# A change to a kernel

A Trainium2 kernel in raw Bass for eight cores. Each change is traced through the code before it is run; then its result is given, and at the end why.

## The inputs

From the reference program:

~~~python
D_MODEL = 1024
BATCH = 1
SEQ = 1024
DEPTH = 1
CONV_CH = D_MODEL
CONV_WIDTH = 31
HEAD_DIM = 128
HEADS_PER_GROUP = 4
ATTN_GROUPS = ((128, 1), (512, 4), (2048, 16))
N_GROUPS = len(ATTN_GROUPS)
N_ATTN_HEADS = HEADS_PER_GROUP * N_GROUPS
ATTN_WIDTH = N_ATTN_HEADS * HEAD_DIM
ATTN_OUT_WIDTH = HEADS_PER_GROUP * HEAD_DIM
BLOCK = 128
D_FF = 2816
EPS = 1e-6
IN_WIDTH = 2 * CONV_CH + 3 * ATTN_WIDTH + 2 * D_MODEL
kernel_name = "hybrid_conformer_dilated_attn_block"
_drawn_inputs = setup_inputs
def setup_inputs(seed: int = 0) -> dict:
    key = jax.random.key(seed)
    ks = jax.random.split(key, 24)
    def w(k, shape, fan_in):
        return jax.random.normal(k, shape, jnp.float32) * (fan_in ** -0.5)
    def gain(k, shape):
        return 1.0 + 0.02 * jax.random.normal(k, shape, jnp.float32)
    def small(k, shape):
        return 0.02 * jax.random.normal(k, shape, jnp.float32)
    Lr = DEPTH
    return {
        "x": jax.random.normal(ks[0], (BATCH, SEQ, D_MODEL), jnp.float32),
        "ffn1_norm": gain(ks[1], (Lr, D_MODEL)),
        "ffn1_w_gate": w(ks[2], (Lr, D_MODEL, D_FF), D_MODEL),
        "ffn1_w_up": w(ks[3], (Lr, D_MODEL, D_FF), D_MODEL),
        "ffn1_w_down": w(ks[4], (Lr, D_FF, D_MODEL), D_FF),
        "mix_norm": gain(ks[5], (Lr, D_MODEL)),
        "w_in": w(ks[6], (Lr, D_MODEL, IN_WIDTH), D_MODEL),
        "conv_dw_kernel": w(ks[7], (Lr, CONV_WIDTH, CONV_CH), CONV_WIDTH),
        "conv_dw_bias": small(ks[8], (Lr, CONV_CH)),
        "conv_ln_gain": gain(ks[9], (Lr, CONV_CH)),
        "conv_ln_bias": small(ks[10], (Lr, CONV_CH)),
        "conv_w_out": w(ks[11], (Lr, CONV_CH, D_MODEL), CONV_CH),
        "attn_w_out": w(ks[12], (Lr, ATTN_OUT_WIDTH, D_MODEL), ATTN_OUT_WIDTH),
        "w_o": w(ks[13], (Lr, D_MODEL, D_MODEL), D_MODEL),
        "ffn2_norm": gain(ks[14], (Lr, D_MODEL)),
        "ffn2_w_gate": w(ks[15], (Lr, D_MODEL, D_FF), D_MODEL),
        "ffn2_w_up": w(ks[16], (Lr, D_MODEL, D_FF), D_MODEL),
        "ffn2_w_down": w(ks[17], (Lr, D_FF, D_MODEL), D_FF),
        "final_norm": gain(ks[18], (D_MODEL,)),
    }
def setup_inputs(seed=0):
    import zlib
    import numpy as np
    out = dict(_drawn_inputs(seed))
    spreads = {}
    factors = {'ffn1_norm': 6.014,
     'mix_norm': 6.257,
     'conv_dw_bias': 34.26,
     'conv_ln_gain': 172.755,
     'conv_ln_bias': 177.68,
     'ffn2_norm': 28.902,
     'final_norm': 24.284}
    for name, (base, spread) in spreads.items():
        noise = np.random.default_rng([zlib.crc32(name.encode()), seed]).standard_normal(out[name].shape)
        drawn = base * np.exp(spread * noise) if base else spread * noise
        out[name] = __import__('jax').numpy.asarray(drawn.astype(out[name].dtype))
    for name, factor in factors.items():
        out[name] = (out[name] * factor).astype(out[name].dtype)
    return out
~~~

## The kernel

This version passes the check below. Parts that the changes do not touch are left out, as marked.

~~~python
from contextlib import ExitStack
import numpy as np
import concourse.bass as bass
from concourse import mybir
F32 = mybir.dt.float32
F32R = mybir.dt.float32r
ALU = mybir.AluOpType
ACT = mybir.ActivationFunctionType
AXX = mybir.AxisListType.X
CORES = 8
P = 128
SEQ = 1024
D_MODEL = 1024
KT = D_MODEL // P
D_FF = 2816
FT = D_FF // P
TAPS = 31
# ... lines 18 to 26 left out
TOKENS = 704
PART = TOKENS // 2
# ... lines 29 to 41 left out
FIRST_TILE = tuple(sum(CHUNKS[:c]) for c in range(len(CHUNKS)))
GRANULE = 512
# ... lines 44 to 49 left out
    for _i in range(_n):
# ... lines 51 to 57 left out
    for _ in range(2):
# ... lines 59 to 61 left out
N_LOADS = len(LOADS)
LANDED = []
for _d, (_, _w) in enumerate(LOADS):
# ... lines 65 to 67 left out
for _d, (_g, _w) in enumerate(LOADS):
# ... lines 69 to 72 left out
    while _first < _w:
# ... lines 74 to 76 left out
        F_OPS.append((_d, _at + _first, _g + _first, _n, _wide))
# ... lines 78 to 90 left out
S_Q = [_take(4) for _ in range(GROUPS)]
for _g in (2, 1, 0):
    S_K[_g] = _take(4)
for _g in (1, 0):
    S_V[_g] = tuple(_take(1) for _ in range(4))
# ... lines 96 to 100 left out
for _n in range(len(FF2) + 1):
    if _n < len(FF2):
        S_UP2.append(_take(KT if FF2[_n] == 512 else KT // 2))
    if _n >= 1:
        S_DOWN2.append(_take(FF2[_n - 1] // P))
N_SLABS = _next
N_DMAS = N_SLABS // 2
SLAB = 1024
# ... lines 109 to 115 left out
for _d in range(N_DMAS):
# ... lines 117 to 120 left out
    _free.append(_slot)
    _before = [_e for _e in range(_d) if SLOT[_e] == _slot]
    SLOT.append(_slot)
    LAST_IN_SLOT.append(_before[-1] if _before else None)
    LOAD_NUMBER.append(len(_before) + 1)
# ... lines 126 to 144 stand in the diff
        BANK_USES.append(BANK_USES[-8])
    B_DOWN.append(len(BANK_USES))
    for _j in range(KT):
        BANK_USES += [("down", KT * _c + _j)] * 2
BANK_FROM = len(BANK_USES) % 8
N_DOWN1 = KT * len(CHUNKS)
# ... lines 151 to 157 stand in the diff
        def sem(name):
            return ctx.enter_context(nc.semaphore(name))
# ... lines 160 to 166 stand in the diff
        slopes = alloc("slopes", [P, N_SLOPES])
        eps = alloc("eps", [P, 1])
        scores_odd = alloc("scores_odd", [P, KEYS])
        rstd = scores_odd[:, 0:TOKENS]
# ... lines 171 to 177 left out
        row_rstd = alloc("row_rstd", [P, 2])
        with ExitStack() as model:
            h_hi = alloc("h_hi", [P, KT, TOKENS], F32R, model)
# ... lines 181 to 186 stand in the diff
            a_hi = alloc("a_hi", [P, SLOTS, P], F32R, attention)
            a_lo = alloc("a_lo", [P, SLOTS, P], F32R, attention)
            n_hi = alloc("n_hi", [P, KT, P], F32R, attention)
            n_lo = alloc("n_lo", [P, KT, P], F32R, attention)
            late_raw = alloc("late_raw", [P, 2, 2 * SLAB], F32, attention)
            alloc("attention_rest", [P, 2 * KT * TOKENS - KEYS - 2 * D_MODEL - 2 * SLOTS * P - 2 * KT * P - 4 * SLAB], F32,
# ... lines 193 to 197 left out
        with ExitStack() as second:
            last_raw = alloc("last_raw", [P, 3, 2 * SLAB], F32, second)
            alloc("attention_place", [P, 2 * KT * TOKENS - 6 * SLAB], F32, second)
            f2_hi = alloc("f2_hi", [P, FT, P], F32R, second)
            f2_lo = alloc("f2_lo", [P, FT, P], F32R, second)
            alloc("x_own_place", [P, sum(BLOCKS) * SLOTS * P + D_MODEL - 2 * FT * P], F32, second)
# ... lines 204 to 210 stand in the diff
            gbuf, hid = squares2[:, 0], squares2[:, 1]
# ... lines 212 to 217 stand in the diff
                y_square = alloc("y_square", [P, KT, P], F32, squares)
            alloc("z_place", [P, KT, 2, CONV_EACH], F32, mixer)
            with ExitStack() as gating:
                u_gate = alloc("u_gate", [P, 2, 2 * CONV_EACH], F32, gating)
                u_val = alloc("u_val", [P, 2, 2 * CONV_EACH], F32, gating)
            with ExitStack() as queries:
                q_tok = alloc("q_tok", [P, 2, SLOTS * P], F32, queries)
            scores_even = alloc("scores_even", [P, KEYS], F32, mixer)
            s_buf = (scores_even, scores_odd)
            ln_rstd = alloc("ln_rstd", [P, P], F32, mixer)
            k_t = [alloc(f"k_t{g}", [P, SLOTS, BLOCKS[g] * P], F32, mixer) for g in range(GROUPS)]
            q_t = [alloc(f"q_t{g}", [P, SLOTS, P], F32, mixer) for g in range(GROUPS)]
# ... lines 230 to 235 stand in the diff
            sq_row = alloc("sq_row", [P, 512], F32, last)
            alloc("ln_place", [P, 2 * KT * 2 * CONV_EACH // 2 + KEYS + P - 3 * D_MODEL - 512], F32, last)
            key_raw = alloc("key_raw", [P, 2, 2 * SLAB], F32, last)
            m_lo = alloc("m_lo", [P, KT, P], F32R, last)
            x2 = alloc("x2", [P, D_MODEL], F32, last)
            h2_hi = alloc("h2_hi", [P, KT, P], F32R, last)
            h2_lo = alloc("h2_lo", [P, KT, P], F32R, last)
            g2 = alloc("g2", [P, 2, 512], F32, last)
        ps = ctx.enter_context(nc.psum_tensor("ps", [P, 8, 512], F32))
        def pair(b):
            return ps[:, b % 8:b % 8 + 2, 0:PART]
# ... lines 247 to 250 left out
        def parts(ap):
            return ap.rearrange("p (h t) -> p h t", h=2)
        def conv_columns(ap):
            return ap[:, NEAR:TOKENS].rearrange("p (s j) -> p s j", s=2)[:, :, CONV_FROM:NEAR_EACH]
# ... lines 255 to 266 left out
        HIDDEN_BANKS, DOWN_BANKS = ((7, 2), (0, 1)), (5, 6)
        slab_loaded = [sem(f"slab_loaded{i}") for i in range(N_SLOTS)]
        first_landed = [sem(f"first_landed{i}") for i in range(3)]
        taps_loaded, first_added = sem("taps_loaded"), sem("first_added")
        load_landed = [sem(f"load_landed{i}") for i in range(2)]
# ... lines 272 to 275 left out
            sem("w_made"))
        first_act, second_act = sem("first_act"), sem("second_act")
        normed, t1_made, t3_made, t2_made, t4_made = (
# ... lines 279 to 287 stand in the diff
        mean_ready, rooted, rstd_ready = sem("mean_ready"), sem("rooted"), sem("rstd_ready")
        gate_ready, gate_scaled, gate_act, gate_weighted = (
            sem("gate_ready"), sem("gate_scaled"), sem("gate_act"), sem("gate_weighted"))
        up_ready, hid_made, f_rounded, f_ready = sem("up_ready"), sem("hid_made"), sem("f_rounded"), sem("f_ready")
# ... lines 292 to 322 left out
        def flat(ap):
            return ap.rearrange("p a b -> p (a b)")
        def raw_slot(d):
            n = SLOT[d]
            if n < N_RAW:
                return flat(raw[:, 4 * n:4 * n + 4, :])
# ... lines 329 to 337 left out
        def ring_slab(w, s):
            at = (G_END + 2 * s) % RING
            return flat(w[:, at:at + 2, :])
        def staged(d, first, n, wide=GRANULE):
            at = STAGE * (d % 2) + first
            return raw[:, at:at + n, 0:wide]
        def ringed(w, g, n, wide=GRANULE):
            return w[:, g % RING:g % RING + n, 0:wide]
        def spare(d):
            return flat(staged(d, 0, 3))[:, 0:4 * PART].rearrange("p (k t) -> p k t", k=4)
        first_part, second_part = slice(0, PART), slice(PART, TOKENS)
        def form(n, hi, t):
# ... lines 350 to 352 left out
            k, part = {FORM_B11: (0, first_part), FORM_T4: (0, second_part), FORM_B21: (4, first_part),
# ... lines 354 to 359 left out
        row_temp = squares2[:, :, :].rearrange("p a (h t) -> p (a h) t", h=2)
        def form_temp(n):
            if n == FORM_B11:
                return row_temp
            return spare({FORM_T1: 0, FORM_T3: 1, FORM_T2: 0, FORM_B21: 1, FORM_T4: 0, FORM_B22: 1}[n])
        block = ctx.enter_context(nc.Block())
# ... lines 366 to 373 stand in the diff
                if d < len(X_BEFORE):
# ... lines 375 to 381 stand in the diff
                    if d == D_TILE[PLAIN]:
                        sp.wait_ge(form_ready, FORM_T4 + 1)
                    elif d == D_TILE[PLAIN] + 1:
                        sp.wait_ge(form_ready, FORM_B22 + 1)
                    sp.dma_start(flat(staged(d, 1, 1)), w_slabs[d][:, 0:GRANULE]).then_inc(load_landed[d % 2], 16)
                    sp.dma_start(flat(staged(d, 4, 3)), w_slabs[d][:, GRANULE:4 * GRANULE]).then_inc(load_landed[d % 2], 16)
                else:
                    sp.dma_start(flat(staged(d, 3, 4)), w_slabs[d]).then_inc(load_landed[d % 2], 16)
                if d == 4:
                    sp.dma_start(slopes[:, :], slopes_in).then_inc(slopes_loaded, 16)
            for d in range(N_DMAS):
                if d < N_RAW:
                    sp.wait_ge(granule_split, sum(LOADS[min(N_LOADS - 2 + d, N_LOADS - 1)]))
                else:
                    if d == EXTRA_FROM[0]:
                        sp.wait_ge(v_ready, sum(BLOCKS))
                    if d == EXTRA_FROM[1]:
                        sp.wait_ge(scores_ready, SLOTS * GROUPS)
                    if d == EXTRA_FROM[2]:
                        sp.wait_ge(n_ready, 1)
                    if d == EXTRA_FROM[3]:
                        sp.wait_ge(yc_gated, 4)
                        sp.wait_ge(ya_gated, 2)
                    if LAST_IN_SLOT[d] is not None:
                        sp.wait_ge(slab_split, 2 * LAST_IN_SLOT[d] + 2)
                sp.dma_start(raw_slot(d), w_slabs[N_LOADS + d]).then_inc(slab_loaded[SLOT[d]], 16)
                if d == 2 * N_RAW:
                    sp.wait_ge(product_ready, 7 * (FT - PLAIN))
                    sp.dma_start(dist[:, :], dists).then_inc(dist_loaded, 16)
            for h in range(2):
                sp.wait_ge(final_made[h], 1)
                sp.dma_start(out[:, h * 512:(h + 1) * 512], mix[:, h * 512:(h + 1) * 512]).then_inc(out_stored, 16)
            sp.wait_ge(out_stored, 32)
# ... lines 415 to 421 stand in the diff
                    pool.wait_ge(mean_ready, 1)
                    pool.wait_ge(w_made, FT - PLAIN)
                    p.tensor_copy(acc[:, :], squares2[:, i % 2]).then_inc(square_added, 1)
                else:
                    pool.wait_ge(square_added, i)
                    p.tensor_tensor(acc[:, :], acc[:, :], squares2[:, i % 2], ALU.add).then_inc(square_added, 1)
# ... lines 428 to 432 left out
            for i in range(KT):
                pool.wait_ge(u_gated, i + 1)
                pool.wait_ge(u_scaled, 2 * i + 2)
                p.tensor_tensor(z[:, i].rearrange("p s j -> p (s j)"), u_val[:, i % 2], u_gate[:, i % 2],
                                ALU.mult).then_inc(z_made, 1)
            pool.wait_ge(o_ready, SLOTS)
            pool.wait_ge(gates_ready, 4)
            pool.dma_start(gain_row[:, :], final_gain.to_broadcast([P, D_MODEL])).then_inc(gain_loaded, 16)
        @block.tensor
        def _(pe):
# ... lines 443 to 452 left out
            def wait_bank(b):
                if b >= 8:
                    what, n = BANK_USES[b - 8]
                    freed = {"gate": gate_scaled, "up": hid_made, "down": down_added, "mean": rooted, "P6": u2_made,
                             "P1": first_gate, "P7": u3_made, "P5": w_made, "P4": c21_made}[what]
                    pe.wait_ge(freed, n + 1)
            def both_parts(b, g, k, moving, start, stop):
                hi, lo = w_hi[:, g % RING, cols(k)], w_lo[:, g % RING, cols(k)]
                m_hi, m_lo = moving
                dst = [pair(b)[:, h] for h in range(2)]
# ... lines 463 to 471 left out
            def statistics(n, dst):
                pe.wait_ge(const_loaded, 16)
                pe.wait_ge(square_added if n else first_added, KT)
# ... lines 475 to 480 stand in the diff
                pe.wait_ge(prep_rounded, k + 1)
                for part, start in ((w_hi, k == 0), (w_lo, False)):
                    for w in range(2):
                        for h in range(2):
                            pe.matmul(pair(B_TILE[0] + 2 * w)[:, h], part[:, g, cols(2 * w + k % 2)],
                                      h_hi[:, k, cols(h, PART)], start=start, stop=False)
                pe.wait_ge(prep_ready, k + 1)
                for w, done in enumerate((gate_ready, up_ready)):
                    for h in range(2):
                        end = pe.matmul(pair(B_TILE[0] + 2 * w)[:, h], w_hi[:, g, cols(2 * w + k % 2)],
# ... lines 491 to 502 stand in the diff
                        if k % 4 == 0:
                            first.then_inc(granule_used, 4 if g == 4 else 1)
# ... lines 505 to 517 left out
            def seven_products(i):
                g, b, n = G_TILE[i], B_TILE[i], i - PLAIN
# ... lines 520 to 535 left out
            def down_part(c, j, first_f, end_f):
                n, b, g = CHUNKS[c], B_DOWN[c] + 2 * j, G_DOWN[c] + j
                if first_f == 0:
                    wait_bank(b)
                    if BANK_USES[b - 8] != BANK_USES[b - 7]:
# ... lines 541 to 584 left out
            end.then_inc(mean_ready, 1)
# ... lines 586 to 799 left out
            def hidden_chunk(n):
# ... lines 801 to 804 left out
                for k in range(KT):
# ... lines 806 to 812 left out
                    elif k == (4 if n == 1 else 0):
# ... lines 814 to 838 left out
            def last_down_chunk(n):
                pe.wait_ge(f2_ready, n + 1)
                for h in range(2):
                    for f in range(4 * n, FT):
# ... lines 843 to 845 left out
                        _, end = products(bank(DOWN_BANKS[h]), (f2_hi[:, f], f2_lo[:, f]), weights(s, cols(h, 512)),
# ... lines 847 to 854 left out
                if n + 2 < len(FF2):
                    hidden_chunk(n + 2)
            last_down_chunk(len(FF2) - 1)
# ... lines 858 to 868 stand in the diff
                    d, at, first, n, wide = F_OPS[ops_done[0]]
                    if d == 0 and at < 6:
                        act.wait_ge(first_landed[at - 3], 16)
                    else:
                        act.wait_ge(load_landed[d % 2], LANDED[d])
                    if LOADS[d][1] == STAGE:
                        made = 2 if at < 2 else 1 if at < 4 else 0 if at < 6 else 3
                        if made:
                            act.wait_ge(sums_made, 3 * (D_TILE.index(d) - PLAIN) + made)
                    if first + n > RING:
                        act.wait_ge(granule_used, first + n - RING)
                    a.activation(ringed(w_hi, first, n, wide), staged(d, at, n, wide), ACT.Copy).then_inc(granule_rounded, n)
                    ops_done[0] += 1
            def split_until(n):
                split_to(G_END)
# ... lines 884 to 889 left out
                        act.wait_ge(granule_used, G_END + 2 * s + 2 - RING)
                    a.activation(ring_slab(w_hi, s), raw_slab(s), ACT.Copy).then_inc(slab_rounded, 1)
                    done[0] = s + 1
# ... lines 893 to 908 stand in the diff
            a.activation(parts(rstd[:, :]), pair(B_TILE[0] + 4), ACT.Sqrt, bias=eps[:, :]).then_inc(rooted, 1)
            def round_form(n):
                a.activation(form_hi(n), form_temp(n), ACT.Copy).then_inc(form_rounded, 1)
            def round_hidden1(i):
                act.wait_ge(hid_made, i + 1)
                a.activation(f_hi[:, i - FIRST_TILE[chunk_of(i)]], hid, ACT.Copy).then_inc(f_rounded, 1)
            def chunk_of(i):
                return max(c for c in range(len(CHUNKS)) if FIRST_TILE[c] <= i)
            def second_gate(i):
                act.wait_ge(w_made, i - PLAIN + 1)
                a.activation(gbuf[:, second_part], gbuf[:, second_part], ACT.Silu).then_inc(second_act, 1)
            for i in range(PLAIN):
                split_to(G_TILE[i] + RING)
                act.wait_ge(gate_scaled, i + 1)
                a.activation(gbuf, gbuf, ACT.Silu).then_inc(gate_act, 1)
# ... lines 924 to 926 left out
                split_to(G_TILE[i] + 2 + RING)
# ... lines 928 to 941 left out
            for c, n in enumerate(CHUNKS):
                for i in range(max(PLAIN, FIRST_TILE[c]), FIRST_TILE[c] + n):
                    if i > FIRST_TILE[c]:
                        second_gate(i - 1)
                    split_to(G_TILE[i] + STAGE + 2)
                    if i > FIRST_TILE[c]:
                        round_hidden1(i - 1)
                    split_to(G_TILE[i] + STAGE + 4)
                    act.wait_ge(product_ready, 7 * (i - PLAIN) + 2)
                    act.wait_ge(hid_made, i)
                    a.activation(gbuf[:, first_part], part_bank(B_TILE[i] + 1), ACT.Copy).then_inc(p1_kept, 1)
                    split_to(G_TILE[i] + STAGE + 6)
                    split_to(G_TILE[i] + STAGE + 7)
                    act.wait_ge(first_gate, i - PLAIN + 1)
                    a.activation(gbuf[:, first_part], gbuf[:, first_part], ACT.Silu).then_inc(first_act, 1)
                if c:
                    second_gate(FIRST_TILE[c] + n - 1)
                    split_to(G_DOWN[c] + KT)
# ... lines 960 to 967 left out
            act.wait_ge(mean_ready, 2)
# ... lines 969 to 1058 left out
            a.activation(y_square[:, :, :], y[:, :, :], ACT.Square).then_inc(y_squared, 1)
# ... lines 1060 to 1070 left out
            for i in range(KT):
                a.activation(y[:, i, :], y[:, i, :], ACT.Silu, scale=vec[:, V_LNG + i:V_LNG + i + 1],
                             bias=vec[:, V_LNB + i:V_LNB + i + 1]).then_inc(y_act, 1)
# ... lines 1074 to 1086 left out
            for j in range(4):
                at_slab(S_WO + WO_LAST[j + 1] if j < 3 else S_UP2[0] + 2)
                act.wait_ge(x2_turned, j + 1)
                for k in (2 * j, 2 * j + 1):
                    a.activation(h2_hi[:, k, :], quarter(TURN_BANK[j])[:, k % 2 * P:k % 2 * P + P], ACT.Copy,
                                 scale=vec[:, V_NORM2 + k:V_NORM2 + k + 1]).then_inc(h2_rounded, 1)
            def row_norm(n, made, per_half):
                for h in range(2):
# ... lines 1095 to 1097 left out
                    a.activation(sq_row[:, :], x2[:, h * 512:(h + 1) * 512], ACT.Square,
# ... lines 1099 to 1132 left out
            act.wait_ge(gained, 1)
            a.activation(mix[:, 0:512], mix[:, 0:512], ACT.Copy, scale=row_rstd[:, 1:2]).then_inc(final_made[0], 1)
        @block.vector
# ... lines 1136 to 1141 stand in the diff
                    d, at, first, n, wide = F_OPS[ops_done[0]]
                    dve.wait_ge(granule_rounded, first + n)
                    v.tensor_tensor(ringed(w_lo, first, n, wide), staged(d, at, n, wide),
                                    ringed(w_hi, first, n, wide).bitcast(F32), ALU.subtract).then_inc(granule_split, n)
                    ops_done[0] += 1
            def split_until(n):
                split_to(G_END)
# ... lines 1149 to 1155 left out
            def prep(n, d, gain):
                g = vec[:, gain + d:gain + d + 1]
                if n:
                    v.tensor_scalar(h_hi[:, d], x_t[:, d], g, None, ALU.mult).then_inc(prep_rounded, 1)
# ... lines 1160 to 1179 stand in the diff
            dve.wait_ge(rstd_ready, 1)
            def normalise(dst, k0, n, part):
                for k in range(n):
                    v.scalar_tensor_tensor(dst[:, k], x_t[:, k0 + k, part], vec[:, V_NORM1 + k0 + k:V_NORM1 + k0 + k + 1],
                                           rstd[:, part], ALU.mult, ALU.mult).then_inc(normed, 1)
# ... lines 1185 to 1187 left out
            def second_half_forms(k0):
# ... lines 1189 to 1192 left out
                dve.wait_ge(normed, 8 + k0 + 2)
                v.tensor_tensor(spare(1)[:, k], spare(1)[:, k], half_sum, ALU.subtract).then_inc(t3_made, 1)
                v.tensor_tensor(spare(0)[:, k], half_sum, spare(0)[:, k], ALU.add).then_inc(t2_made, 1)
# ... lines 1196 to 1203 stand in the diff
                dve.wait_ge(gate_act, i + 1)
                v.tensor_tensor(gbuf, gbuf, rstd[:, :], ALU.mult).then_inc(gate_weighted, 1)
                if i == 1:
# ... lines 1207 to 1210 left out
                    second_half_forms(2)
                if i == 3:
                    normalise(spare(1), 4, 4, first_part)
# ... lines 1214 to 1220 stand in the diff
                    rest_of_form(FORM_T1)
                if i == 2:
                    rest_of_form(FORM_T3)
# ... lines 1224 to 1228 left out
                v.tensor_tensor(f_lo[:, i], hid, f_hi[:, i].bitcast(F32), ALU.subtract).then_inc(f_ready, 1)
            dve.wait_ge(f_ready, PLAIN)
            normalise(row_temp, 0, 4, first_part)
            rest_of_form(FORM_B21)
            rest_of_form(FORM_T4)
            def first_sums(i):
                d = D_TILE[i]
                dve.wait_ge(load_landed[d % 2], LANDED[d])
                at = STAGE * (d % 2)
                v.tensor_tensor(staged(d, 2, 2), raw[:, at + 1:at + 5:3, :],
                                staged(d, 6, 1).broadcast_to([P, 2, GRANULE]), ALU.add).then_inc(sums_made, 1)
            def second_sum(i):
                d = D_TILE[i]
                dve.wait_ge(sums_made, 3 * (i - PLAIN) + 1)
                v.tensor_tensor(staged(d, 0, 1), staged(d, 3, 1), staged(d, 1, 1), ALU.add).then_inc(sums_made, 1)
            def third_sum(i):
                d = D_TILE[i]
                dve.wait_ge(sums_made, 3 * (i - PLAIN) + 2)
                v.tensor_tensor(staged(d, 6, 1), staged(d, 0, 1), staged(d, 5, 1), ALU.add).then_inc(sums_made, 1)
            def second_gate(i):
                n, b = i - PLAIN, B_TILE[i]
                dve.wait_ge(product_ready, 7 * n + 7)
                dve.wait_ge(t5_made, n + 1)
                v.tensor_tensor(gbuf[:, second_part], part_bank(b + 3), gbuf[:, second_part], ALU.add).then_inc(w_made, 1)
            def make_hidden(i):
# ... lines 1254 to 1257 left out
                v.tensor_tensor(hid, hid, gbuf, ALU.mult).then_inc(hid_made, 1)
            def rest_of_hidden1(i, f):
                dve.wait_ge(f_rounded, i + 1)
                v.tensor_tensor(f_lo[:, f], hid, f_hi[:, f].bitcast(F32), ALU.subtract).then_inc(f_ready, 1)
            for c, n in enumerate(CHUNKS):
                for i in range(max(PLAIN, FIRST_TILE[c]), FIRST_TILE[c] + n):
                    g, b, u = G_TILE[i], B_TILE[i], i - PLAIN
# ... lines 1265 to 1267 left out
                    split_to(g + STAGE)
                    if i > FIRST_TILE[c]:
                        make_hidden(i - 1)
                    split_to(g + STAGE + 2)
                    dve.wait_ge(p1_kept, u + 1)
                    v.tensor_tensor(half_sum[:, 0], part_bank(b), gbuf[:, first_part], ALU.subtract).then_inc(u2_made, 1)
# ... lines 1274 to 1278 left out
                    v.tensor_tensor(half_sum[:, 1], half_sum[:, 0], part_bank(b + 2), ALU.add).then_inc(u3_made, 1)
# ... lines 1280 to 1282 left out
                    v.tensor_tensor(hid[:, second_part], half_sum[:, 1], part_bank(b + 3), ALU.subtract).then_inc(c22_made, 1)
# ... lines 1284 to 1288 left out
                    v.tensor_tensor(hid[:, first_part], half_sum[:, 1], part_bank(b + 4), ALU.add).then_inc(c21_made, 1)
# ... lines 1290 to 1293 left out
                    v.tensor_tensor(gbuf[:, first_part], part_bank(b + 1), gbuf[:, first_part],
                                    ALU.add).then_inc(first_gate, 1)
                last = FIRST_TILE[c] + n - 1
                following = CHUNKS[c + 1] if c + 1 < len(CHUNKS) else 0
                if c:
                    second_gate(last)
                    split_to(G_DOWN[c] + KT)
                    make_hidden(last)
                for j in range(KT):
                    if c and j == 0:
                        if following:
                            first_sums(last + 1)
                        rest_of_hidden1(last, n - 1)
                    if following and j == (0 if c else 3):
                        if not c:
                            first_sums(last + 1)
                        second_sum(last + 1)
                        third_sum(last + 1)
                    if following and j == (4 if c else 5):
                        first_sums(last + 2)
                        second_sum(last + 2)
                        third_sum(last + 2)
                    split_to(G_DOWN[c] + (j + RING if c or j >= 3 else KT))
# ... lines 1317 to 1319 left out
                    v.scalar_tensor_tensor(parts(x_t[:, j]), pair(B_DOWN[c] + 2 * j), 0.5, parts(x_t[:, j]), ALU.mult,
                                           ALU.add).then_inc(down_added, 1)
# ... lines 1322 to 1336 left out
            v.tensor_scalar(half_rstd[:, :], tok_rstd[:, OWN_BLOCK:OWN_BLOCK + 1], 0.5, None, ALU.mult).then_inc(half_made, 1)
            conv_done = [0]
            def conv_steps(count):
                for n in range(conv_done[0], min(conv_done[0] + count, CONV_STEPS)):
                    i = 2 * (n // (2 * TAPS)) + n % 2
# ... lines 1342 to 1348 stand in the diff
                        dve.wait_ge(z_made, i + 2)
                    if n >= 2:
                        dve.wait_ge(conv_step, n - 1)
                    if o == 0:
                        v.tensor_scalar(y[:, i, :], src, k, vec[:, V_DWB + i:V_DWB + i + 1], ALU.mult,
                                        ALU.add).then_inc(conv_step, 1)
                    else:
                        v.scalar_tensor_tensor(y[:, i, :], src, k, y[:, i, :], ALU.mult, ALU.add).then_inc(conv_step, 1)
# ... lines 1357 to 1359 left out
            for i in range(KT):
                at_slab(S_U + 2 * i)
                for w, dst in enumerate((u_gate, u_val)):
# ... lines 1363 to 1367 left out
                    v.tensor_tensor(two(dst[:, i % 2]), two(bank(U_BANK[i % 2][w])[:, 0:2 * CONV_EACH]),
                                    conv_columns(rstd[:, :]), ALU.mult).then_inc(u_scaled, 1)
# ... lines 1370 to 1373 left out
            def keep_keys(g, m):
                (lo, hi), n = SPAN[g], (2 - g) * SLOTS + m
                dve.wait_ge(k_ready, n + 1)
                v.tensor_tensor(k_t[g][:, m, :], bank(4 + K_UNIT + n)[:, 0:hi - lo], rstd[:, lo:hi],
                                ALU.mult).then_inc(k_made, 1)
# ... lines 1379 to 1386 left out
            dve.wait_ge(slopes_loaded, 16)
            dve.wait_ge(dist_loaded, 16)
            def soften(m):
                for g in range(GROUPS):
# ... lines 1391 to 1393 left out
                    v.scalar_tensor_tensor(s_buf[m % 2][:, at], dist[:, at], slopes[:, n:n + 1],
                                           bank(SCORE_BANKS[m][g])[:, 0:BLOCKS[g] * P], ALU.mult,
                                           ALU.add).then_inc(biased, 1)
# ... lines 1397 to 1399 left out
                v.tensor_scalar(neg_max[:, m:m + 1], denom[:, m:m + 1], -SCALE, None, ALU.mult).then_inc(max_negated, 1)
# ... lines 1401 to 1442 left out
            v.tensor_tensor(y[:, :, :], y[:, :, :], over_tiles(ln_rstd[:, :]), ALU.mult).then_inc(y_scaled, 1)
# ... lines 1444 to 1450 left out
            for h in range(2):
# ... lines 1452 to 1454 left out
                v.scalar_tensor_tensor(mix_a[:, at], gates[:, 1, at], 1.0, bank(YA_BANKS[h]), ALU.add,
                                       ALU.mult).then_inc(ya_gated, 1)
# ... lines 1457 to 1460 left out
            for j in range(4):
# ... lines 1462 to 1465 left out
                v.scalar_tensor_tensor(mix[:, at], gates[:, 0, at], 1.0, quarter(YC_BANK[j]), ALU.add,
                                       ALU.mult).then_inc(yc_gated, 1)
                dve.wait_ge(ya_gated, j // 2 + 1)
                dve.wait_ge(yc_gated, j + 1)
                v.tensor_tensor(mix[:, at], mix[:, at], mix_a[:, at], ALU.add).then_inc(mixed, 1)
# ... lines 1471 to 1474 left out
            def rest_of_h2(j):
                dve.wait_ge(h2_rounded, 2 * j + 2)
                for k in (2 * j, 2 * j + 1):
                    v.scalar_tensor_tensor(h2_lo[:, k, :], quarter(TURN_BANK[j])[:, k % 2 * P:k % 2 * P + P],
                                           vec[:, V_NORM2 + k:V_NORM2 + k + 1], h2_hi[:, k, :].bitcast(F32),
                                           ALU.mult, ALU.subtract).then_inc(h2_ready, 1)
            for j in range(5):
                if j < 4:
# ... lines 1483 to 1485 left out
                    v.scalar_tensor_tensor(x2[:, at], quarter(WO_BANK[j]), 0.5, x_own[:, at], ALU.mult,
                                           ALU.add).then_inc(x2_made, 1)
# ... lines 1488 to 1490 left out
            def row_factor(n):
                dve.wait_ge(row_squared, 2 * n + 2)
                v.tensor_tensor(row_sq[:, n, 0:1], row_sq[:, n, 0:1], row_sq[:, n, 1:2], ALU.add).then_inc(row_summed, 1)
# ... lines 1494 to 1498 left out
            def weigh_hidden(n):
# ... lines 1500 to 1503 left out
                v.scalar_tensor_tensor(f2[:, n % 2, 0:FF2[n]], bank(HIDDEN_BANKS[n % 2][1])[:, 0:FF2[n]], row_rstd[:, 0:1],
                                       g2[:, n % 2, 0:FF2[n]], ALU.mult, ALU.mult).then_inc(f2_made, 1)
# ... lines 1506 to 1522 left out
            for h in range(2):
                at = slice(h * 512, (h + 1) * 512)
                dve.wait_ge(down2_ready, h + 1)
                v.scalar_tensor_tensor(x2[:, at], bank(DOWN_BANKS[h]), 0.5, x2[:, at], ALU.mult, ALU.add).then_inc(x3_made, 1)
            dve.wait_ge(gain_loaded, 16)
            for h in range(2):
                at = slice(h * 512, (h + 1) * 512)
                dve.wait_ge(x3_made, h + 1)
                v.tensor_tensor(mix[:, at], x2[:, at], gain_row[:, at], ALU.mult).then_inc(gained, 1)
# ... lines 1532 to 1534 left out
            v.tensor_scalar(mix[:, 512:1024], mix[:, 512:1024], row_rstd[:, 1:2], None, ALU.mult).then_inc(final_made[1], 1)
def _shape_constants():
    consts = np.zeros((P, N_CONST), np.float32)
# ... lines 1538 to 1550 left out
def _distances(core):
    tokens = _column_tokens(core)
    query = tokens[OWN:OWN + P, None]
    cols = []
    for g, (lo, hi) in enumerate(SPAN):
        key = tokens[None, lo:hi]
        back = query - key
        steps = back // DILATION[g]
        valid = (key >= 0) & (back >= 0) & (back % DILATION[g] == 0) & (steps <= P)
        cols.append(np.where(valid, steps, MASKED))
    return np.concatenate(cols, axis=1).astype(np.float32)
def _columns(w, first):
    return w[:, first:first + P].reshape(KT, P, P).transpose(1, 0, 2).reshape(P, SLAB)
def _loads(t):
    gate, up, down = (t[n][0] for n in ("ffn1_w_gate", "ffn1_w_up", "ffn1_w_down"))
# ... lines 1566 to 1580 left out
def _slabs(t):
# ... lines 1582 to 1611 left out
    rows = t["conv_w_out"][0].reshape(2, 4, P, 4, 256)
    for j in range(4):
        for half in range(2):
            yield rows[half, :, :, j].transpose(1, 0, 2).reshape(P, SLAB)
    rows = t["w_o"][0].reshape(2, 4, P, 4, 256)
    for j, half in WO_ORDER:
        yield rows[half, :, :, j].transpose(1, 0, 2).reshape(P, SLAB)
    gate, up, down = (t[n][0] for n in ("ffn2_w_gate", "ffn2_w_up", "ffn2_w_down"))
    for n in range(len(FF2) + 1):
        if n < len(FF2):
            first, wide = 512 * n, FF2[n]
            both = np.stack([w[:, first:first + wide].reshape(KT, P, wide) for w in (gate, up)], axis=2)
            per = SLAB // (2 * wide)
            both = both.reshape(KT // per, per, P, 2 * wide)
            for s in range(KT // per):
                yield both[s].transpose(1, 0, 2).reshape(P, SLAB)
# ... lines 1628 to 1631 left out
def kernel(**inputs):
    import concourse.bacc as _bacc
    from concourse.bass_utils import run_bass_kernel_spmd as _run
    t = {name: np.asarray(a) for name, a in inputs.items()}
    w_slabs = np.zeros((N_LOADS + N_DMAS, P, 2 * SLAB), np.float32)
    for d, load in enumerate(_loads(t)):
        w_slabs[d] = load
    for s, slab in enumerate(_slabs(t)):
        w_slabs[N_LOADS + s // 2, :, s % 2 * SLAB:(s % 2 + 1) * SLAB] = slab
    feature_cols = [t[n].reshape(KT, P).T for n in
                    ("ffn1_norm", "mix_norm", "ffn2_norm", "conv_ln_gain", "conv_ln_bias", "conv_dw_bias")]
    taps = t["conv_dw_kernel"][0].reshape(TAPS, KT, P).transpose(2, 1, 0).reshape(P, KT * TAPS)
# ... lines 1644 to 1650 stand in the diff
    }
    in_maps = []
    for core in range(CORES):
        x_cols = np.zeros((D_MODEL, TOKENS), np.float32)
# ... lines 1655 to 1663 stand in the diff
    r = _run(nc, in_maps, core_ids=list(range(CORES)))
    result = np.empty((1, SEQ, D_MODEL), np.float32)
    for core in range(CORES):
        first = WINDOW * (core // 2) + core % 2
        result[0, first:first + WINDOW:2] = r.results[core]["out_rows"]
    return result
~~~

## The check

Each version is built for the chip and then run in the instruction-level simulator with its race detector on. The run must end, and the outputs must be finite and agree with the reference within bounds. A version can fail by a data race, a semaphore race, a deadlock, NaN or inf, wrong values, a read of memory that it has not written, or a refusal by the build. The simulator fills memory that was never written with NaN and refuses most reads of bytes that still belong to an earlier tile. The race detector takes semaphore waits and drains, with what follows from them, as order. Queue order serves between TensorE's matmuls and transposes, except in the row-tile case below; on another engine it does not order a compute instruction's write after an earlier compute instruction's read, whatever the distance. It also counts as data races, when nothing orders them, two engines on one PSUM bank and 32-partition quadrant, reads included; two matmuls from different row tiles of one tiling mode into one bank and quadrant; and two Pool instructions in which different Q7 cores both read or both write the same 16 partitions, the cores being counted from each operand's start partition. A wait on an engine's compute instruction covers its earlier compute instructions. Most reads of SBUF or PSUM bytes last written under another tensor's name are refused, padding included.

## Change 1, to the kernel above

~~~diff
--- before.py
+++ after.py
@@ -126,19 +126,25 @@
 N_SLOTS = N_RAW + sum(len(_slots) for _slots in EXTRA_SLOTS)
 X_BEFORE = (0, 4, 6, 7)
 V_NORM1, V_MIX, V_NORM2, V_LNG, V_LNB, V_DWB = range(0, 48, 8)
-V_TAPS = 48
-N_VEC = V_TAPS + KT * TAPS
+N_VEC = 48
+N_WARM = 6
 C_IDENT, C_MEAN = 0, P
 N_CONST = 2 * P
 N_SLOPES = SLOTS * GROUPS
-BANK_USES, B_TILE, B_DOWN = [], [], []
+BANK_USES, B_TILE, B_UP, B_DOWN = [], [], [], []
 for _c, _n in enumerate(CHUNKS):
     for _i in range(FIRST_TILE[_c], FIRST_TILE[_c] + _n):
         B_TILE.append(len(BANK_USES))
         if _i < PLAIN:
-            BANK_USES += [("gate", _i)] * 2 + [("up", _i)] * 2
+            BANK_USES += [("gate", _i)] * 2
+            if _i == 1:
+                BANK_USES += BANK_USES[-8:-4]
+            B_UP.append(len(BANK_USES))
+            BANK_USES += [("up", _i)] * 2
             if _i == 0:
                 BANK_USES += [("mean", 0)] * 2
+            elif _i == 1:
+                BANK_USES += BANK_USES[-8:-6]
         else:
             BANK_USES += [(_what, _i - PLAIN) for _what in ("P6", "P1", "P7", "P5", "P4")]
     if len(BANK_USES) % 2:
@@ -151,7 +157,7 @@
 FORM_T1, FORM_T3, FORM_T2, FORM_B21, FORM_T4, FORM_B11, FORM_B22 = range(7)
 UNITS = [("q", 1), ("q", 2), ("q_t", 1), ("q", 3), ("q_t", 2), ("q_t", 3)] + [("k", _n + 1) for _n in range(SLOTS * GROUPS)]
 Q_UNIT, Q_T_UNIT, K_UNIT = (0, 1, 3), (2, 4, 5), 6
-def build_block(nc, x_in, w_slabs, vecs, consts, slopes_in, dists, final_gain, out):
+def build_block(nc, first_in, x_in, w_slabs, taps_in, consts, slopes_in, dists, final_gain, out):
     with ExitStack() as ctx:
         def alloc(name, shape, dt=F32, scope=ctx):
             return scope.enter_context(nc.sbuf_tensor(name, shape, dt))
@@ -160,7 +166,7 @@
         raw = alloc("raw", [P, 2 * STAGE, GRANULE])
         w_hi = alloc("w_hi", [P, RING, GRANULE], F32R)
         w_lo = alloc("w_lo", [P, RING, GRANULE], F32R)
-        vec = alloc("vec", [P, N_VEC])
+        taps = alloc("taps", [P, KT * TAPS])
         const = alloc("const", [P, N_CONST])
         ident = const[:, C_IDENT:C_IDENT + P]
         mean_ones = const[:, C_MEAN:C_MEAN + P]
@@ -181,6 +187,9 @@
             h_lo = alloc("h_lo", [P, KT, TOKENS], F32R, model)
             t_hi = alloc("t_hi", [P, 3, 4, PART], F32R, model)
             t_lo = alloc("t_lo", [P, 3, 4, PART], F32R, model)
+        with ExitStack() as opening:
+            alloc("h_first", [P, 2 * KT * TOKENS], F32, opening)
+            squares1 = alloc("squares1", [P, KT, TOKENS], F32, opening)
         with ExitStack() as attention:
             p_t = alloc("p_t", [P, KEYS], F32, attention)
             gates = alloc("gates", [P, 2, D_MODEL], F32, attention)
@@ -204,7 +213,10 @@
             later_raw = alloc("later_raw", [P, 2 * SLAB], F32, second)
         alloc("h_place", [P, 2 * KT * TOKENS + 24 * PART])
         with ExitStack() as ffn1:
-            x_t = alloc("x_t", [P, KT, TOKENS], F32, ffn1)
+            x_and_norms = alloc("x_and_norms", [P, N_VEC + KT * TOKENS], F32, ffn1)
+            vec = x_and_norms[:, 0:N_VEC]
+            x_t = x_and_norms[:, N_VEC:].rearrange("p (k t) -> p k t", k=KT)
+            first_load = x_and_norms[:, 0:N_VEC + TOKENS]
             f_hi = alloc("f_hi", [P, max(CHUNKS), TOKENS], F32R, ffn1)
             f_lo = alloc("f_lo", [P, max(CHUNKS), TOKENS], F32R, ffn1)
             squares2 = alloc("squares2", [P, 2, TOKENS], F32, ffn1)
@@ -212,6 +224,7 @@
             acc = alloc("acc", [P, TOKENS], F32, ffn1)
             half_sum = acc[:, :].rearrange("p (h t) -> p h t", h=2)
         with ExitStack() as mixer:
+            alloc("norms_place", [P, N_VEC], F32, mixer)
             with ExitStack() as convolution:
                 z = alloc("z", [P, KT, 2, CONV_EACH], F32, convolution)
             with ExitStack() as squares:
@@ -230,6 +243,7 @@
             own_hi = alloc("own_hi", [P, KT, P], F32R, mixer)
             own_lo = alloc("own_lo", [P, KT, P], F32R, mixer)
         with ExitStack() as last:
+            alloc("norms_kept", [P, N_VEC], F32, last)
             mix_a = alloc("mix_a", [P, D_MODEL], F32, last)
             mix = alloc("mix", [P, D_MODEL], F32, last)
             m_hi = alloc("m_hi", [P, KT, P], F32R, last)
@@ -279,9 +293,9 @@
             sem("normed"), sem("t1_made"), sem("t3_made"), sem("t2_made"), sem("t4_made"))
         form_rounded, form_ready = sem("form_rounded"), sem("form_ready")
         slab_rounded, slab_split, slab_used = sem("slab_rounded"), sem("slab_split"), sem("slab_used")
-        vec_loaded, const_loaded, slopes_loaded = sem("vec_loaded"), sem("const_loaded"), sem("slopes_loaded")
+        const_loaded, slopes_loaded = sem("const_loaded"), sem("slopes_loaded")
         dist_loaded, gain_loaded = sem("dist_loaded"), sem("gain_loaded")
-        eps_made, table_loaded = sem("eps_made"), sem("table_loaded")
+        eps_made, table_loaded, zeros_made = sem("eps_made"), sem("table_loaded"), sem("zeros_made")
         x_loaded = [sem(f"x_loaded{d}") for d in range(KT)]
         prep_rounded, prep_ready = sem("prep_rounded"), sem("prep_ready")
         squared, square_added = sem("squared"), sem("square_added")
@@ -366,8 +380,9 @@
         @block.sync
         def _(sp):
             for i in range(4):
-                sp.dma_start(flat(staged(0, 3 + i, 1)), w_slabs[0][:, i * GRANULE:(i + 1) * GRANULE]).then_inc(
-                    first_landed[i] if i < 3 else load_landed[0], 16)
+                if i < 2:
+                    sp.dma_start(flat(staged(0, 3 + i, 1)), w_slabs[0][:, i * GRANULE:(i + 1) * GRANULE]).then_inc(
+                        first_landed[i], 16)
                 d = 2 * i + 1
                 sp.dma_start(x_t[:, d], x_in[d]).then_inc(x_loaded[d], 16)
             for d in range(1, N_LOADS):
@@ -375,7 +390,7 @@
                     sp.wait_ge(x_loaded[X_BEFORE[d]], 16)
                 if d == 2:
                     sp.dma_start(const[:, :], consts).then_inc(const_loaded, 16)
-                    sp.dma_start(vec[:, V_TAPS:N_VEC], vecs[:, V_TAPS:N_VEC]).then_inc(taps_loaded, 16)
+                    sp.dma_start(taps[:, :], taps_in).then_inc(taps_loaded, 16)
                 if d >= 2:
                     sp.wait_ge(granule_split, sum(LOADS[d - 2]))
                 if LOADS[d][1] == STAGE:
@@ -415,7 +430,6 @@
         @block.gpsimd
         def _(pool):
             p = nc.gpsimd
-            pool.dma_start(vec[:, 0:V_TAPS], vecs[:, 0:V_TAPS]).then_inc(vec_loaded, 16)
             for i in range(KT):
                 pool.wait_ge(squared, KT + i + 1)
                 if i == 0:
@@ -475,6 +489,9 @@
                 for h in range(2):
                     end = pe.matmul(dst(h), mean_ones, acc[:, cols(h, PART)], start=True, stop=True)
                 return end
+            pe.wait_ge(zeros_made, 1)
+            for _ in range(N_WARM):
+                pe.matmul(pair(B_TILE[0] + 4)[:, 0], gbuf[:, 0:P], gbuf[:, first_part], start=True, stop=True)
             for k in range(KT):
                 g = k // 2
                 pe.wait_ge(granule_split, g + 1)
@@ -491,12 +508,13 @@
                                         h_lo[:, k, cols(h, PART)], start=False, stop=k == KT - 1)
                     if k == KT - 1:
                         end.then_inc(done, 1)
-            statistics(0, lambda h: pair(B_TILE[0] + 4)[:, h]).then_inc(mean_ready, 1)
             def plain_tile(i):
                 for w, done in enumerate((gate_ready, up_ready)):
-                    b = B_TILE[i] + 2 * w
+                    b = B_UP[i] if w else B_TILE[i]
                     wait_bank(b)
                     for k in range(KT):
+                        if i == 1 and w == 0 and k == 2:
+                            statistics(0, lambda h: pair(B_TILE[0] + 4)[:, h]).then_inc(mean_ready, 1)
                         g = G_TILE[i] + 2 * w + k // 4
                         pe.wait_ge(granule_split, g + 1)
                         first, end = both_parts(b, g, k % 4, (h_hi[:, k], h_lo[:, k]), k == 0, k == KT - 1)
@@ -858,11 +876,15 @@
         @block.scalar
         def _(act):
             a = nc.scalar
-            act.dma_start(x_t[:, 0], x_in[0]).then_inc(x_loaded[0], 16)
+            act.dma_start(first_load, first_in).then_inc(x_loaded[0], 16)
             act.wait_ge(eps_made, 1)
             a.activation(row_rstd[:, 0:1], eps[:, :], ACT.Copy).then_inc(table_loaded, 1)
             for d in range(2, KT, 2):
                 act.dma_start(x_t[:, d], x_in[d]).then_inc(x_loaded[d], 16)
+                if d < KT - 2:
+                    i = d // 2 + 1
+                    act.dma_start(flat(staged(0, 3 + i, 1)), w_slabs[0][:, i * GRANULE:(i + 1) * GRANULE]).then_inc(
+                        first_landed[i] if i < 3 else load_landed[0], 16)
             done, ops_done = [0], [0]
             def split_to(g):
                 while ops_done[0] < len(F_OPS) and F_OPS[ops_done[0]][2] < g:
@@ -893,16 +915,24 @@
             def at_slab(s):
                 split_until(s + N_W)
             def square(n, i):
-                if i >= 2:
-                    act.wait_ge(square_added if n else first_added, i - 1)
-                a.activation(squares2[:, i % 2], x_t[:, i], ACT.Square).then_inc(squared, 1)
+                if n and i >= 2:
+                    act.wait_ge(square_added, i - 1)
+                a.activation(squares2[:, i % 2] if n else squares1[:, i], x_t[:, i], ACT.Square).then_inc(squared, 1)
             split_to(1)
-            act.wait_ge(vec_loaded, 16)
             for d in range(KT):
+                if d in (2, 6):
+                    split_to(2 if d == 2 else 4)
                 act.wait_ge(x_loaded[d], 16)
                 a.activation(h_hi[:, d], x_t[:, d], ACT.Copy,
                              scale=vec[:, V_NORM1 + d:V_NORM1 + d + 1]).then_inc(prep_rounded, 1)
-                split_to(min(d + 2, 4))
+                if d == 2:
+                    square(0, 0)
+                    square(0, 1)
+                elif d == 3:
+                    split_to(3)
+                    square(0, 2)
+                    square(0, 3)
+            for d in range(4, KT):
                 square(0, d)
             split_to(RING)
             act.wait_ge(mean_ready, 1)
@@ -1136,6 +1166,7 @@
         def _(dve):
             v = nc.vector
             v.memset(eps[:, :], EPS).then_inc(eps_made, 1)
+            v.memset(gbuf[:, first_part], 0.0).then_inc(zeros_made, 1)
             done, ops_done = [0], [0]
             def split_to(g):
                 while ops_done[0] < len(F_OPS) and F_OPS[ops_done[0]][2] < g:
@@ -1160,20 +1191,29 @@
                 dve.wait_ge(prep_rounded, KT * n + d + 1)
                 v.scalar_tensor_tensor(h_lo[:, d], x_t[:, d], g, h_hi[:, d].bitcast(F32), ALU.mult,
                                        ALU.subtract).then_inc(prep_ready, 1)
+            def add_square(d):
+                dve.wait_ge(squared, d + 1)
+                if d == 1:
+                    v.tensor_tensor(acc[:, :], squares1[:, 0], squares1[:, 1], ALU.add).then_inc(first_added, 2)
+                else:
+                    dve.wait_ge(first_added, d)
+                    v.tensor_tensor(acc[:, :], acc[:, :], squares1[:, d], ALU.add).then_inc(first_added, 1)
             split_to(1)
             for d in range(KT):
+                if d in (2, 6):
+                    split_to(2 if d == 2 else 4)
                 dve.wait_ge(x_loaded[d], 16)
-                if d == 0:
-                    dve.wait_ge(vec_loaded, 16)
                 prep(0, d, V_NORM1)
-                split_to(min(d + 2, 4))
-                if d == 1:
-                    dve.wait_ge(squared, 2)
-                    v.tensor_tensor(acc[:, :], squares2[:, 0], squares2[:, 1], ALU.add).then_inc(first_added, 2)
-                elif d:
-                    dve.wait_ge(squared, d + 1)
-                    dve.wait_ge(first_added, d)
-                    v.tensor_tensor(acc[:, :], acc[:, :], squares2[:, d % 2], ALU.add).then_inc(first_added, 1)
+                if d == 2:
+                    add_square(1)
+                elif d == 3:
+                    split_to(3)
+                    add_square(2)
+                    add_square(3)
+            for d in (4, 5, 6):
+                add_square(d)
+            split_to(6)
+            add_square(7)
             split_to(RING)
             dve.wait_ge(rooted, 1)
             v.reciprocal(rstd[:, :], rstd[:, :]).then_inc(rstd_ready, 1)
@@ -1196,8 +1236,6 @@
             for i in range(PLAIN):
                 split_to(G_TILE[i] + RING)
                 dve.wait_ge(gate_ready, i + 1)
-                if i == 0:
-                    dve.wait_ge(first_added, KT)
                 v.tensor_tensor(parts(gbuf), pair(B_TILE[i]), parts(rstd[:, :]), ALU.mult).then_inc(gate_scaled, 1)
                 if i == 1:
                     normalise(spare(1), 0, 4, second_part)
@@ -1214,7 +1252,7 @@
                 split_to(G_TILE[i] + 2 + RING)
                 dve.wait_ge(up_ready, i + 1)
                 dve.wait_ge(gate_weighted, i + 1)
-                v.tensor_tensor(parts(hid), pair(B_TILE[i] + 2), parts(gbuf), ALU.mult).then_inc(hid_made, 1)
+                v.tensor_tensor(parts(hid), pair(B_UP[i]), parts(gbuf), ALU.mult).then_inc(hid_made, 1)
                 if i == 0:
                     normalise(spare(0), 0, 4, first_part)
                 if i == 1:
@@ -1342,7 +1380,7 @@
                     o = n % (2 * TAPS) // 2
                     at = (TAPS + 1) // 2 - o // 2
                     src = z[:, i, o % 2, at:at + P]
-                    k = vec[:, V_TAPS + i * TAPS + TAPS - 1 - o:V_TAPS + i * TAPS + TAPS - o]
+                    k = taps[:, i * TAPS + TAPS - 1 - o:i * TAPS + TAPS - o]
                     if n == 0:
                         dve.wait_ge(taps_loaded, 16)
                     if n % (2 * TAPS) == 0:
@@ -1644,7 +1682,7 @@
     consts, slope_cols = _shape_constants()
     shared = {
         "w_slabs": w_slabs,
-        "vecs": np.ascontiguousarray(np.concatenate(feature_cols + [taps], axis=1)),
+        "taps_in": np.ascontiguousarray(taps),
         "consts": consts,
         "slopes_in": slope_cols,
         "final_gain": np.ascontiguousarray(t["final_norm"].reshape(1, D_MODEL)),
@@ -1655,9 +1693,10 @@
         for col, token in enumerate(_column_tokens(core)):
             if token >= 0:
                 x_cols[:, col] = t["x"][0, token]
-        in_maps.append({"x_in": x_cols.reshape(KT, P, TOKENS), "dists": _distances(core), **shared})
+        x_cols = x_cols.reshape(KT, P, TOKENS)
+        in_maps.append({"first_in": np.concatenate(feature_cols + [x_cols[0]], axis=1), "x_in": x_cols, "dists": _distances(core), **shared})
     nc = _bacc.Bacc("TRN2", target_bir_lowering=False, num_devices=CORES)
-    names = ("x_in", "w_slabs", "vecs", "consts", "slopes_in", "dists", "final_gain")
+    names = ("first_in", "x_in", "w_slabs", "taps_in", "consts", "slopes_in", "dists", "final_gain")
     args = [nc.dram_tensor(n, in_maps[0][n].shape, F32, kind="ExternalInput").ap() for n in names]
     out = nc.dram_tensor("out_rows", (P, D_MODEL), F32, kind="ExternalOutput").ap()
     build_block(nc, *args, out)
~~~

### Trace

1. The diff in order.
 - Constants: V_TAPS goes, N_VEC = 48, N_WARM = 6. B_UP is added, and tile 1 gets filler entries in BANK_USES.
 - Signature: first_in and taps_in replace vecs.
 - `taps` [P, 248] replaces `vec` [P, 296].
 - A scope `opening` puts squares1 over the t_hi/t_lo place.
 - x_and_norms holds vec and x_t, and the mixer and last scopes get 48-column placeholders.
 - vec_loaded goes, zeros_made arrives.
 - SP issues granules 0 and 1 of load 0 and ACT issues 2 and 3. The Pool vec DMA goes.
 - PE: six warm matmuls, and statistics(0) moves into tile 1.
 - ACT and DVE: new order of splits, preps and squares, the squares now going to squares1. The wait `first_added, KT` at i == 0 goes.
 - The up read uses B_UP, the taps index loses its offset, and the host builds first_in.

2. Bank table by hand.
 - Tile 0: gate at 0,1, up at 2,3, mean at 4,5.
 - Tile 1: gate at 6,7. The length is now 8, so `BANK_USES[-8:-4]` copies entries 0..3 (gate 0, up 0) to 8..11. B_UP[1] = 12, with up 1 at 12,13. The length is 14, so `BANK_USES[-8:-6]` copies entries 6,7 (gate 1) to 14,15.
 - Tile 2: gate at 16, where wait_bank reads entry 8, gate 0, so gate_scaled >= 1. Its up at 18 reads entry 10, up 0, so hid_made >= 1.
 - Tile 3: gate at 20 reads entry 12, up 1, so hid_made >= 2. Its up at 22 reads entry 14, gate 1, so gate_scaled >= 2.
 - Tile 1's up at 12 reads entry 4, mean, so rooted >= 1.
 - Each physical bank waits on its real last user. Starts stay even, so pair() never runs past bank 7. BANK_FROM moves by 6; how bank() uses it is left out.

3. Does the moved statistics(0) disturb the open group of gate 1? That group lies in banks 6,7, and the statistics go to banks 4,5 with start=True. The Trainium skill's PSUM page says the clear covers only the bank written, so the partial sums survive. ACT reads banks 4,5 after mean_ready, and the next PE write there, up 1, waits for rooted.

4. Can the move deadlock?
 - PE needs granule_split >= 5 at tile 1, k = 0, taking G_TILE[1] = 4 from the `g == 4` line, and then first_added >= 8.
 - DVE runs add_square(4), (5), (6), then split_to(6), then add_square(7), and only afterwards waits for rooted.
 - ACT runs squares 4..7, then split_to(RING), then waits for mean_ready. Load 1 is issued without any split wait.
 - Granule ops wait for granule_used only past RING. RING's value is left out, but the passing code already did split_to(RING) before its mean_ready wait, and G_TILE[i] + RING is used as a lookahead beyond a whole tile.
 - No cycle shows: rooted follows mean_ready, and nothing ahead of mean_ready needs rooted.

5. Early ACT/DVE loops.
 - ACT: split_to(1), preps 0 and 1, split_to(2), prep 2, squares 0 and 1, prep 3, split_to(3), squares 2 and 3, preps 4 and 5, split_to(4), preps 6 and 7, squares 4..7.
 - DVE follows the same split points. add_square(1) waits squared >= 2, which ACT reaches straight after prep 2. add_square(2) waits squared >= 3 and first_added >= 2. The last waits squared >= 8 and first_added >= 7.
 - first_added ends at 2 + 6 = 8, the value statistics waits for. squared still counts 8, so the Pool's `KT + i + 1` holds.

6. Is squares1 safe over t_hi and t_lo?
 - h_first is 11264 floats, exactly h_hi plus h_lo, so squares1 starts at t_hi. It is 5632 floats; t_hi is 4224 and t_lo as much. So squares1[:, 6:8] covers the first 1408 floats of t_lo.
 - DVE reads those and DVE may later write t_lo, and queue order does not order a write after a read. The chain add_square(7), first_added = 8, PE statistics, mean_ready, ACT rooted, and DVE's wait on rooted closes it.
 - ACT's later t_hi writes come after its own mean_ready wait, which covers both the DVE reads and its own square writes. Every square is written under the name squares1 before DVE reads it.

7. Warm matmuls.
 - They read gbuf[:, 0:128] and gbuf[:, 0:352], inside the memset of gbuf[:, first_part], and wait for zeros_made. The output is 352 fp32 columns in bank 4, under 512.
 - Could DVE overwrite gbuf while PE reads? gbuf's next writer is gate_scaled of tile 0, which waits gate_ready >= 1, a later PE increment. ACT's squares no longer go to squares2 in this phase. Bank 4 is then rewritten by PE in order, with start=True.

8. The removed `first_added, KT` wait guarded the squares2 place against DVE's own reads. Those reads are now of squares1, and rooted is waited before the loop. acc is read by statistics and next written as half_sum in the PLAIN loop, again after rooted. Closed.

9. Who fills vec before its first read?
 - first_load is columns 0:752, and first_in is six [128, 8] arrays plus [128, 704], so 752 columns. It increments x_loaded[0]. ACT's and DVE's d = 0 steps both wait for that before using V_NORM1, so dropping vec_loaded loses nothing.
 - Later reads (V_LNG, V_NORM2, V_DWB) need the bytes to live on. ffn1, mixer and last all start after h_place, and norms_place and norms_kept cover the same 48 columns, with no printed writer. The last writer's name remains x_and_norms.
 - The remaining tensors of the three scopes shift together by 192 bytes, and taps is 48 floats smaller than the old vec, so the space is even.

10. DMA semaphores. ACT at d = 2 gives i = 2, first_landed[2]; at d = 4 gives i = 3, load_landed[0]. d = 6 is excluded. SP's load 2 also increments load_landed[0], but only after granule_split >= sum(LOADS[0]), which follows ACT's wait on the first 16. The increments cannot mix. SP's x_loaded[4] wait is fed by ACT, which blocks only on eps_made before that DMA.

11. Taps. The host array keeps its [P, 248] layout, and `i * TAPS + TAPS - 1 - o` is the old index less 48. The DMA fills all of taps, and taps_loaded is waited at n == 0. The argument order of names matches the signature.

12. Weighing. The riskiest new access is squares1 lying over t_hi/t_lo, closed by `dve.wait_ge(rooted, 1)` behind the statistics chain. Next is the bank renumbering, closed by the filler entries; the left-out use of BANK_FROM is the residual doubt. No printed line leads to a fault, so a pass is expected.

Verdict before the run: it passes the check (chance of passing: 86 in 100).

### Result

The version passed the check.

## Why change 1 passed

A near version read memory that it had not written, or went out of bounds:

~~~text
RuntimeError: Attempt to read data for sbuf tensor x_t (id: 49) accessed memory that's potentially conflicting with
  - first_load (line 163, 
~~~

From that version to this one:

~~~diff
--- before.py
+++ after.py
@@ -213,9 +213,9 @@
             later_raw = alloc("later_raw", [P, 2 * SLAB], F32, second)
         alloc("h_place", [P, 2 * KT * TOKENS + 24 * PART])
-        with ExitStack() as loading:
-            first_load = alloc("first_load", [P, N_VEC + TOKENS], F32, loading)
-        vec = alloc("vec", [P, N_VEC])
         with ExitStack() as ffn1:
-            x_t = alloc("x_t", [P, KT, TOKENS], F32, ffn1)
+            x_and_norms = alloc("x_and_norms", [P, N_VEC + KT * TOKENS], F32, ffn1)
+            vec = x_and_norms[:, 0:N_VEC]
+            x_t = x_and_norms[:, N_VEC:].rearrange("p (k t) -> p k t", k=KT)
+            first_load = x_and_norms[:, 0:N_VEC + TOKENS]
             f_hi = alloc("f_hi", [P, max(CHUNKS), TOKENS], F32R, ffn1)
             f_lo = alloc("f_lo", [P, max(CHUNKS), TOKENS], F32R, ffn1)
@@ -225,4 +225,5 @@
             half_sum = acc[:, :].rearrange("p (h t) -> p h t", h=2)
         with ExitStack() as mixer:
+            alloc("norms_place", [P, N_VEC], F32, mixer)
             with ExitStack() as convolution:
                 z = alloc("z", [P, KT, 2, CONV_EACH], F32, convolution)
@@ -243,4 +244,5 @@
             own_lo = alloc("own_lo", [P, KT, P], F32R, mixer)
         with ExitStack() as last:
+            alloc("norms_kept", [P, N_VEC], F32, last)
             mix_a = alloc("mix_a", [P, D_MODEL], F32, last)
             mix = alloc("mix", [P, D_MODEL], F32, last)
@@ -875,5 +877,5 @@
         def _(act):
             a = nc.scalar
-            act.dma_start(first_load[:, :], first_in).then_inc(x_loaded[0], 16)
+            act.dma_start(first_load, first_in).then_inc(x_loaded[0], 16)
             act.wait_ge(eps_made, 1)
             a.activation(row_rstd[:, 0:1], eps[:, :], ACT.Copy).then_inc(table_loaded, 1)
~~~

The change could most easily have broken where one DMA fills both the norm gains and the first slice of x. `act.dma_start(first_load, first_in)` writes columns 0:752 (48 + 704). In the passing version `x_and_norms = alloc("x_and_norms", [P, N_VEC + KT * TOKENS], F32, ffn1)` is one tensor, and `vec`, `x_t` and `first_load` are slices of it. The bytes are therefore written and read under a single name, and the `x_loaded[0]` wait orders the d = 0 reads after the DMA.

The near version allocated `first_load` as its own tensor in a scope `loading`, with `vec` and `x_t` allocated afterwards over the same place. Its DMA wrote `first_load[:, :]`. The message names a read of `x_t` in conflict with `first_load`: bytes last written under another tensor's name. The deciding rule, stated by the check, is that most such reads are refused; the message shows it for this one. Data and address were likely right there, since `vec` (48 columns) and `x_t` followed in the same order.

`norms_place` and `norms_kept` hold the 48 columns in the later scopes. No printed line writes under those names, so late reads of `vec` still find their last writer in `x_and_norms`.

The trace in hindsight. The forecast was right. Step 9 decided it: 752 columns, the `x_loaded[0]` wait, and the surviving name `x_and_norms`. Recounted: entries 8 to 11 of BANK_USES repeat gate 0 and up 0, entries 14 and 15 repeat gate 1; `first_added` ends at 8; squares1's last 1408 floats lie in t_lo. Step 4 rests partly on left-out constants (RING), and on `G_TILE[1]` read from the `g == 4` line; step 2 left the use of BANK_FROM open. The pass settles those doubts for the simulator; a chip run was not made. Step 12 ranked squares1 over t_hi and t_lo as the riskiest access, while the near version failed at the storage of step 9.

To carry over. When one DMA is made to fill what were two tensors, check that every later read of the data it wrote goes through the tensor object the DMA wrote, and that later scopes keep the place of whatever is still to be read (here the 48 columns of `vec`) without writing it.
